# A change to a kernel

A Trainium2 kernel in raw Bass. Each change is traced through the code before it is run; then its result is given, and at the end why.

## The inputs

From the reference program:

~~~python
D_MODEL = 1024
BATCH = 1
SEQ = 512
DEPTH = 1
EPS = 1e-6
NEG = -1e30
A_HEADS = 8
A_KV_HEADS = 2
A_HEAD_DIM = 64
WINDOW = 128
BLOCK = 128
N_BUCKETS = 32
MAX_DISTANCE = 128
B_HEADS = 8
Q_LORA = 384
KV_LORA = 256
NOPE_DIM = 64
ROPE_DIM = 32
V_DIM = 64
ROPE_THETA = 10000.0
A_WIDTH = A_HEADS * A_HEAD_DIM
B_WIDTH = B_HEADS * V_DIM
MIX_WIDTH = A_WIDTH + B_WIDTH
IN_SPLITS = (A_WIDTH, A_KV_HEADS * A_HEAD_DIM, A_KV_HEADS * A_HEAD_DIM, Q_LORA, KV_LORA, ROPE_DIM)
IN_WIDTH = sum(IN_SPLITS)
N_EXPERTS = 16
EXPERT_FF = 1024
CAPACITY_FACTOR = 2
GRID_W = 64
CTX_LEN = 256
N_MIXERS = 2
A_HEADS_2 = 4
A_DK = 128
A_DV = 256
N_DIR = 2
CHUNK = 64
D_FF = 2816
A_PROJ = 2 * A_HEADS_2 * A_DK + A_HEADS_2 * A_DV + D_MODEL + 2 * N_DIR * A_HEADS_2
N_A = sum(1 for i in range(DEPTH) if i % N_MIXERS == 0)
N_B = DEPTH - N_A
_drawn_inputs = setup_inputs
def setup_inputs(seed=0):
    out = dict(first_inputs(seed))
    for name, value in second_inputs(seed + 1).items():
        if name != "x":
            out[name + "_2"] = value
    return out
def setup_inputs(seed=0):
    import zlib
    import numpy as np
    out = dict(_drawn_inputs(seed))
    spreads = {}
    factors = {'a_sink': 8.0,
     'b_mod_2': 3.183,
     'g_mix_2': 3.853,
     'g_ffn_2': 5.35,
     'a_head_gain_2': 8.0,
     'f_b_conv_2': 8.0}
    for name, (base, spread) in spreads.items():
        noise = np.random.default_rng([zlib.crc32(name.encode()), seed]).standard_normal(out[name].shape)
        drawn = base * np.exp(spread * noise) if base else spread * noise
        out[name] = __import__('jax').numpy.asarray(drawn.astype(out[name].dtype))
    for name, factor in factors.items():
        out[name] = (out[name] * factor).astype(out[name].dtype)
    return out
~~~

## The kernel

This version passes the check below. Parts that the changes do not touch are left out, as marked.

~~~python
from contextlib import ExitStack
import math
import numpy as np
import concourse.bass as bass
from concourse import mybir
F32 = mybir.dt.float32
F32R = mybir.dt.float32r
ALU = mybir.AluOpType
ACT = mybir.ActivationFunctionType
AX = mybir.AxisListType
P = 128
S = 512
D = 1024
NT = S // P
KD = D // P
HALF = 512
AH, AKV, AD = 8, 2, 64
CQ, CKV, ROPE, NOPE, VD = 384, 256, 32, 64, 64
BH, BW = 8, 96
QKW = (AH + AKV) * AD
ZR = AKV * AD + CQ + CKV + ROPE
ZCH = 480
# ... lines 23 to 37 left out
W_IN, W_QB, W_KVB, W_O = 0, 11520, 13824, 16384
XR = 24576
PERS = 28672
T16 = 33280
Z = 37376
QKV = 43136
SPARE = 51328
HC = 53192
WORDS = 55240
SHARED = {
    "pe_front": "pe_ln1 pe_vec pe_bvec pe_vec2 pe_xT pe_z pe_T",
    "pe_window": "pe_As pe_At pe_Ao pe_mod",
    "pe_latent": "pe_qb pe_kv pe_mc pe_bT pe_Bs pe_Bt pe_Bo pe_on",
# ... lines 51 to 53 left out
    "act_moe": "x_sil x_aT x_xe_a x_xT_a x_ye_a x_yhi cx_hh cx_wh cxe wg_hi gpc",
    "dve_moe": "x_selcur x_onehot x_GT x_xe_d x_xT_d x_gcol x_act x_ye_d x_ylo x_add cx_hl cx_wl wg_lo",
    "pe_mlstm": "pe_kr pe_rg pe_mb pe_Ms pe_St pe_Mo pe_yT pe_w2",
# ... lines 57 to 63 stand in the diff
    "act_mlstm": "cnh gb bb D C0 yf ym yn_a yT_h w2hi",
    "act_ffn": "cv1 cs gh whi hh fin_a",
    "pool_mlstm": "vone kp dmm qs yo",
    "pool_ffn": "hl gl_lo",
    "dve_stats": "rs1e rs1 stA stA_e stA_r stC_e stC_r st2r st2e st2i rO1 rO3 rs2e rs2 rs3e rs3 rsAe rsA rsMe rsM rs4e rs4 rs5h rs5e rs5",
# ... lines 69 to 76 stand in the diff
    "pe_ctx": "pe_hcT pe_vc",
    "dve_proj": "xs hT hT_m gsel0 gsel plo gl gc gabs lf bc cc mm bm Gr Mn cn ql v_d mcol Rb",
    "dve_mlstm": "cnl dm W Cs Mw3 Mw2 Mr yb yn yT_l w2lo x2m x2",
# ... lines 80 to 91 left out
    def inc(self, name, key=0, by=1):
        shared = SEM_OF.get(name, name)
        self.count[shared] = self.count.get(shared, 0) + by
        self.here[name, key] = self.count[shared]
        return self.sem(name), by
    def at(self, name, key=0):
        return self.sem(name), self.value(name, key)
# ... lines 99 to 124 left out
def program(nc, I, out, known):
# ... lines 126 to 129 left out
    with ctx:
        M = Marks(nc, ctx, known)
        inc, at = M.inc, M.at
        base = -(-nc.sbuf_base // 32) * 32
        SB = ctx.enter_context(nc.sbuf_tensor("sb", [P, WORDS], F32))
        def place(name, off, n, dtype):
            return nc.alloc_sbuf_tensor_at(name, [P, n], dtype, offset=base + 4 * off)
# ... lines 137 to 143 left out
        PS = ctx.enter_context(nc.psum_tensor("ps", [P, 8 * HALF], F32))
        def sb(off, *shape):
            n = int(np.prod(shape))
            v = SB[:, off:off + n]
            if len(shape) == 2:
                return v.rearrange("p (a b) -> p a b", a=shape[0])
            if len(shape) == 3:
                return v.rearrange("p (a b c) -> p a b c", a=shape[0], b=shape[1])
            return v
        def view(v, *shape):
            return v.rearrange("p (a b) -> p a b", a=shape[0])
        def bank(b, n=HALF):
            return PS[:, b * HALF:b * HALF + n]
# ... lines 157 to 166 left out
        tabq, tabk = small(4, 4, 16), small(4, 4, 16)
# ... lines 168 to 174 left out
        negB, sumB = small(32), small(32)
        mc = small(2, 48)
# ... lines 177 to 181 left out
        wg = view(place("gate_weights", where[0], KD * 16, F32)[:, :], KD)
# ... lines 183 to 192 left out
        modrow = small(3, HALF)
        vrow = small(2, P)
        csil = small(KD, 32)
        R_MOD = place("r_mod", MODROW, 3 * HALF, F32R)
# ... lines 197 to 206 stand in the diff
        junk = sb(QKV + 7168, D)
        zsq = sb(XR, NT, QKW)
# ... lines 209 to 214 stand in the diff
        pA = sb(XR, 8, 384)
        ptA = sb(T16 + 2048, 4, 384)
        oT = view(place("x_ot", T16, KD * S, F32)[:, :], KD)
        wo_hi, wo_lo = view(R_LOW[:, 0:KD * D], KD), view(R_MID[:, 4096:4096 + KD * D], KD)
        oT_hi = [R_LOW[:, 8192 + k * S:8192 + (k + 1) * S] for k in range(4)] \
            + [place(f"r_oh{k}", o, S, F32R)[:, :] for k, o in enumerate((Z + 4096, Z + 4608, Z + 5120, SPARE))]
        oT_lo = [R_TOP[:, k * S:(k + 1) * S] for k in range(KD)]
        qb = sb(QKV, NT, 768)
        kb = sb(QKV + 3072, NT, 768)
# ... lines 224 to 231 stand in the diff
        sumO = sb(10240, 2, S)
        sqG = sb(11264, 2, 256)
        rO = mxA[:, 0:8]
        h2 = sb(Z, NT, D)
        h2T = sb(QKV + 4096, 2, KD, P)
        g2row = sb(QKV + 6144, D)
        junk2 = sb(SPARE + 512, D)
        lpart = [sb(SPARE + 1536 + P * i, P) for i in range(2)]
        lsel = max8.rearrange("p a b -> p (a b)")
        wr_g = csil
        rows16 = sb(Z + 4096, 2, S)
        scan16, work = rows16[0:16, 0, :], rows16[0:16, 1, :]
        sel = sb(SPARE, S)[0:16, :]
        SLOT_AT = [RING + SLOT * n for n in range(12)] + [T16, T16 + SLOT]
# ... lines 246 to 381 left out
        bank_of = {}
        EXPERT_ORDER = [("g", 0), ("u", 0), ("g", 1), ("u", 1), ("y", 0), ("y", 1)]
        @block.tensor
        def _(pe):
# ... lines 386 to 392 left out
            def nb(key, *freed_by, banks=8):
                b = turn[0] % banks
                turn[0] += 1
                bank_of[key] = claim(b, *freed_by)
                return b
            def split_product(o, a_hi, a_lo, b_hi, b_lo, first, last):
                pe.matmul(o, a_hi, b_hi, start=first, stop=False)
                pe.matmul(o, a_hi, b_lo, start=False, stop=False)
                return pe.matmul(o, a_lo, b_hi, start=False, stop=last)
# ... lines 402 to 423 left out
            for half in range(2):
                if half:
                    pe.wait_ge(*at("vec_in", "last"))
                    pe.transpose(bank(nb("vec2", ("cols2", 0)), P), vrow[:, 1, :], ident).then_inc(*inc("pe_vec2"))
                for k in range(KD):
# ... lines 429 to 442 left out
                    for i in range(6):
# ... lines 444 to 448 left out
                        tok, col = slice(t * P, (t + 1) * P), slice(c * ZCH, (c + 1) * ZCH)
# ... lines 450 to 458 left out
            for j in range(10):
                freed = ("qT_" + "da"[j % 2], j) if j < 4 else ("kz", 3) if j == 4 else ("cT", j - 5)
                b = nb(("T", j), freed)
                for t in range(NT):
# ... lines 463 to 466 left out
                    src = zqk[:, t, j * P:(j + 1) * P] if j < 5 else zr[:, t, (j - 4) * P:(j - 3) * P]
# ... lines 468 to 475 left out
            def a_scores(b):
                n, g = divmod(b, 2)
                lo, hi = keys(n)
                for i in range(4):
                    h = 4 * g + i
                    x = nb(("As", b, i), ("As", (b, i)), banks=5)
                    r = slice(64 * (h % 2), 64 * (h % 2) + 64)
# ... lines 483 to 495 left out
            for r in range(3):
                claim(5 + r, ("modrow", r))
            pe.wait_ge(*at("csil"))
            for b in range(8):
                n, g = divmod(b, 2)
                lo, hi = keys(n)
# ... lines 502 to 508 stand in the diff
                    pe.wait_ge(*at("Ap", (b, i)))
                    for kk in range(nk):
                        tr = pe.transpose(bank(x)[:, kk * P:(kk + 1) * P], pA[:, 4 * (b % 2) + i, kk * P:(kk + 1) * P], ident)
                    tr.then_inc(*inc("pe_At", (b, i)))
                x = nb(("Ao", b), ("oTa", b), banks=5)
                for i0 in (0, 2):
                    for i in (i0, i0 + 1):
                        pe.wait_ge(*at("ptA_" + "da"[i % 2], (b, i)))
                    for kk in range(nk):
                        for i in (i0, i0 + 1):
                            o = PS[64 * (i % 2):64 * (i % 2) + 64, x * HALF + (i // 2) * P:x * HALF + (i // 2 + 1) * P]
# ... lines 520 to 543 stand in the diff
                    x = fixed(5 + r, ("mc", r), ("mc", r))
                    pe.wait_ge(*at("modrow", r))
                    for q in range(4):
                        tr = pe.transpose(bank(x)[:, q * P:(q + 1) * P], modrow[:, r, q * P:(q + 1) * P], ident)
# ... lines 548 to 551 left out
            def b_heads(h):
                for j, src in enumerate((qb, kb)):
                    x = fixed(5 + j, ("bT", h, j), (("ql_b", "kl_b")[j], h))
                    for t in range(NT):
                        tr = pe.transpose(PS[0:BW, x * HALF + t * P:x * HALF + (t + 1) * P], src[:, t, h * BW:(h + 1) * BW], ident)
                    tr.then_inc(*inc("pe_bT", (h, j)))
            def first_heads():
                for h in range(2):
                    for j in range(2):
                        fixed(2 * h + j, ("bT", h, j), (("ql_b", "kl_b")[j], h))
# ... lines 562 to 568 stand in the diff
                            tr = pe.transpose(PS[0:BW, x * HALF + t * P:x * HALF + (t + 1) * P], src[:, t, h * BW:(h + 1) * BW], ident)
                            if t == NT - 1:
                                tr.then_inc(*inc("pe_bT", (h, j)))
            def b_scores(u):
                h, n = b_unit(u)
                if u % 2 == 0:
                    pe.wait_ge(*at("ql_b", h))
                    pe.wait_ge(*at("kl_b", h))
                x = fixed(u % 3, ("Bs", u), ("Be", u))
                (q_hi, k_hi), (q_lo, k_lo) = qkT_hi[h % 4], qkT_lo[h % 4]
                c = slice(n * P, (n + 1) * P)
                split_product(bank(x), q_hi[:, c], q_lo[:, c], k_hi, k_lo, True, True).then_inc(*inc("pe_Bs", u))
            def b_values(g):
                x = fixed(7, ("Bo", g), ("oTb", g))
                for kk in range(NT):
                    for e in range(2):
# ... lines 585 to 587 left out
                        mm = pe.matmul(PS[64 * e:64 * e + 64, x * HALF:x * HALF + 256], vb[:, kk, h * VD:(h + 1) * VD],
                                       pT[g % 2][e][:, kk, :], start=(kk == 0), stop=(kk == NT - 1), skip_group_check=True)
                mm.then_inc(*inc("pe_Bo", g))
            def out_squares(i):
                x = fixed(7 if i else 4, ("on", i), ("rO1", i))
                pe.wait_ge(*(at("sumG", 7) if i else at("sumA", 3)))
# ... lines 594 to 602 left out
            for u in range(32):
# ... lines 604 to 606 left out
                pe.wait_ge(*at("Bp", u))
# ... lines 608 to 617 left out
            def out_product(t, part, hfs=(0, 1)):
                for hf in hfs:
                    x = nb(("wo", t, part, hf), ("x1", (t, part, hf)), banks=7)
                    tok, col = slice(t * P, (t + 1) * P), slice(hf * HALF, (hf + 1) * HALF)
                    for k in range(4 * part, 4 * part + 4):
                        if t == 0 and hf == 0:
                            pe.wait_ge(*at("wol", k))
                            pe.wait_ge(*at("oTl", k))
# ... lines 626 to 1135 left out
        def rotate(eng, buf, x1, x2, tabs, shape, name, key):
            n = int(np.prod(shape))
            tt = [buf[:, j * n:(j + 1) * n].rearrange("p (a c) -> p a c", a=shape[0]) for j in range(4)]
            for j, x in enumerate((x1, x2, x1, x2)):
                a = eng.tensor_tensor(tt[j], x, tabs[j], ALU.mult)
            a.then_inc(*inc(name + "_t", key))
            eng.wait_ge(*at(name + "_t", key))
            eng.tensor_tensor(x1, tt[0], tt[1], ALU.subtract)
            return eng.tensor_tensor(x2, tt[2], tt[3], ALU.add)
        @block.scalar
        def _(eng):
            act_ = nc.scalar.activation
            def copy(o, i_, scale=1.0, bias=0.0):
                return act_(o, i_, ACT.Identity, bias=bias, scale=scale)
# ... lines 1150 to 1173 left out
            def w_round(k):
                if k == 0:
                    for c in range(3):
                        col = slice(c * ZCH, (c + 1) * ZCH)
                        eng.wait_ge(*at(f"w_first{c}"))
                        copy(w_in_hi[:, 0, col], w_in[:, 0, col]).then_inc(*inc("wi_h", (0, c)))
# ... lines 1180 to 1189 left out
            for k in range(1, KD):
# ... lines 1191 to 1195 left out
                if k == 5:
                    eng.wait_ge(*at("bvec"))
                    eng.dma_start(bvec_dram, bvec[0:AH, :].unsqueeze(1).broadcast_to([AH, P, S])).then_inc(*inc("bvec_out", 0, 16))
# ... lines 1199 to 1244 left out
            def a_exp(b, parts):
                for i in parts:
# ... lines 1247 to 1250 left out
                    act_(t_, t_, ACT.Exp, bias=negA[:, x:x + 1], accum_out=sumA[:, x:x + 1]).then_inc(*inc("Ae", (b, i)))
                    if i == 3:
                        eng.wait_ge(*at("esA0", b))
                        act_(esA[:, 4 * b:4 * b + 4], esA[:, 4 * b:4 * b + 4], ACT.Exp).then_inc(*inc("Aes", b))
            def a_turned(b, i):
# ... lines 1256 to 1259 left out
                copy(ptA[:, i, 0:w], bank(bank_of["At", b, i], w)).then_inc(*inc("ptA_a", (b, i)))
            a_exp(0, range(4))
            for b in range(8):
# ... lines 1263 to 1274 left out
                act_(sqA[:, n % 2, 2 * g:2 * g + 2, :], bank(bank_of["Ao", b], 256).rearrange("p (a q) -> p a q", a=2),
                     ACT.Square).then_inc(*inc("sqA", b))
                for e in range(2):
# ... lines 1278 to 1302 stand in the diff
                act_(st2[:, :, t, :], st2[:, :, t, :], ACT.Sqrt).then_inc(*inc("st2s", t))
            def b_q(h):
                if h >= 4:
                    eng.wait_ge(*at("pe_Bs", 8 * (h // 2 - 2) + 7))
                for j, (name, col) in enumerate((("qh", qcolB[0:BW, :]), ("kh", col2[0:BW, C_BKN:C_BKN + 1]))):
                    eng.wait_ge(*at("pe_bT", (h, j)))
                    x = bank_of["bT", h, j]
                    copy(qkT_hi[h % 4][j], PS[0:BW, x * HALF:(x + 1) * HALF], scale=col).then_inc(*inc(name, h))
            def b_exp(u):
                if u >= 4:
                    eng.wait_ge(*at("pe_Bt", u - 4))
                eng.wait_ge(*at("negB", u))
                act_(pB[u % 4], bank(bank_of["Bs", u]), ACT.Exp, bias=negB[:, u:u + 1],
                     accum_out=sumB[:, u:u + 1]).then_inc(*inc("Be", u))
            def b_out(g):
                eng.wait_ge(*at("pe_Bo", g))
                if g >= 4:
                    eng.wait_ge(*at("sumG", g - 2))
# ... lines 1321 to 1333 left out
            for r in range(3):
                eng.wait_ge(*at("pe_mod", 15))
                copy(modrow[:, r, :], bank(5 + r)).then_inc(*inc("modrow", r))
# ... lines 1337 to 1375 left out
            def context_cols(ks):
                for k in ks:
                    eng.wait_ge(*at("pe_hcT", k // 2))
                    o = k % 2 * CTXN
                    act_(hcT[:, k, :], bank(bank_of["hcT", k // 2])[:, o:o + CTXN], ACT.Identity, scale=gsc[:, k:k + 1],
                         bias=mc[:, 1, k:k + 1]).then_inc(*inc("hcT", k))
# ... lines 1382 to 1491 left out
            for t in range(NT):
# ... lines 1493 to 1495 left out
                act_(sb(T16, D), x_res[:, t, :], ACT.Square, accum_out=ssq[:, 8 + t:9 + t]).then_inc(*inc("ssq3", t))
# ... lines 1497 to 1503 left out
            def h_cols(k):
                eng.wait_ge(*at("pe_hT", k))
                act_(hT_x[k], bank(bank_of["hT", k]), ACT.Identity, scale=gs1[:, k:k + 1], bias=mc[:, 0, k:k + 1]).then_inc(*inc("hT_a", k))
# ... lines 1507 to 1707 left out
        def _(eng):
# ... lines 1709 to 1716 left out
            def x_rest(half, ks):
                for k in ks:
                    eng.wait_ge(*at("xT_h", (half, k | 1)))
                    c = slice(half * 256, (half + 1) * 256)
                    ve.scalar_tensor_tensor(xT_lo[k][:, c], bank(xT_bank(half, k))[:, (k % 2) * 256:(k % 2 + 1) * 256],
                                            col1[:, C_LN1 + k:C_LN1 + k + 1], xT_hi[k][:, c].bitcast(F32),
                                            ALU.mult, ALU.subtract).then_inc(*inc("xT_l", (half, k)))
            def w_rest(k):
                for c in range(1 if k else 3):
                    col = slice(0, 3 * ZCH) if k else slice(c * ZCH, (c + 1) * ZCH)
                    eng.wait_ge(*at("wi_h", (k, c)))
                    ve.tensor_tensor(w_in_lo[:, k, col], w_in[:, k, col], w_in_hi[:, k, col].bitcast(F32),
                                     ALU.subtract).then_inc(*inc("wi_l", (k, c)))
# ... lines 1730 to 1746 left out
            for t in range(NT):
# ... lines 1748 to 1770 left out
                ve.tensor_tensor(v, v, st[:, t, 0:10].unsqueeze(2).broadcast_to([P, 10, AD]), ALU.mult).then_inc(*inc("zqk", t))
# ... lines 1772 to 1779 left out
            ve.tensor_tensor(kr, kr, st[:, :, 12:13].broadcast_to([P, NT, ROPE]), ALU.mult).then_inc(*inc("kr0"))
# ... lines 1781 to 1783 left out
            for j in range(5):
                eng.wait_ge(*at("pe_T", 5 + j))
                ve.tensor_scalar(cqT[:, j, :], bank(bank_of["T", 5 + j]), col1[:, C_CQ + j:C_CQ + j + 1], None, ALU.mult).then_inc(*inc("cT", j))
# ... lines 1787 to 1809 left out
            for b in range(8):
# ... lines 1811 to 1813 left out
                x = slice(4 * b, 4 * b + 4)
                eng.wait_ge(*at("Aes", b))
# ... lines 1816 to 1829 left out
                if b % 2 == 0 and b:
                    sum_a(b // 2 - 1)
# ... lines 1832 to 1840 stand in the diff
                ve.tensor_reduce(st2[:, 0, t, :], v[:, :, 0:NOPE], AX.X, ALU.add)
                ve.tensor_reduce(st2[:, 2, t, :], v[:, :, NOPE:BW], AX.X, ALU.add)
# ... lines 1843 to 1850 stand in the diff
                                 ALU.add).then_inc(*inc("st2r", t))
                eng.wait_ge(*at("st2r", t))
                mean_eps(st2[:, 0:2, t, :], st2[:, 0:2, t, :], NOPE)
                mean_eps(st2[:, 2, t, :], st2[:, 2, t, :], ROPE).then_inc(*inc("st2e", t))
            def l_norm(t):
# ... lines 1856 to 1858 left out
                q3, k3 = (v[:, t, :].rearrange("p (h w) -> p h w", w=BW) for v in (qb, kb))
                for j, (o, n) in enumerate(((q3[:, :, 0:NOPE], NOPE), (k3[:, :, 0:NOPE], NOPE), (q3[:, :, NOPE:BW], ROPE))):
                    a = ve.tensor_tensor(o, o, st2[:, j, t, :].unsqueeze(2).broadcast_to([P, BH, n]), ALU.mult)
                a.then_inc(*inc("qkn", t))
            def l_rotate(t):
                q3 = qb[:, t, :].rearrange("p (h w) -> p h w", w=BW)
                eng.wait_ge(*at("qkn", t))
# ... lines 1866 to 1878 stand in the diff
            def mod_cols():
                for r in range(3):
                    eng.wait_ge(*at("pe_mc", r))
                    src = bank(bank_of["mc", r]).rearrange("p (q j w) -> p j q w", q=4, j=4)
                    for v in range(2):
                        a = ve.tensor_tensor(mc[:, v, 16 * r:16 * r + 16].rearrange("p (j q) -> p j q", j=4), src[:, :, :, v],
                                             col1[:, C_BMOD + 16 * r:C_BMOD + 16 * r + 16].rearrange("p (j q) -> p j q", j=4), ALU.add)
                    a.then_inc(*inc("mc", r))
                eng.wait_ge(*at("mc", 2))
                for o, sc, g in ((gs1, mc[:, 0, 8:16], C_GMIX), (gsc, mc[:, 1, 8:16], C_GMIX), (gs2, mc[:, 0, 32:40], C_GFFN)):
                    a = ve.scalar_tensor_tensor(o, sc, 1.0, col1[:, g:g + 8], ALU.add, ALU.mult)
                a.then_inc(*inc("gcols"))
            def b_rest(h):
                for j, (name, col) in enumerate((("q", qcolB[0:BW, :]), ("k", col2[0:BW, C_BKN:C_BKN + 1]))):
                    eng.wait_ge(*at(name + "h", h))
                    x = bank_of["bT", h, j]
                    ve.scalar_tensor_tensor(qkT_lo[h % 4][j], PS[0:BW, x * HALF:(x + 1) * HALF], col,
                                            qkT_hi[h % 4][j].bitcast(F32), ALU.mult, ALU.subtract).then_inc(*inc(name + "l_b", h))
            def b_max(u):
                eng.wait_ge(*at("pe_Bs", u))
                ve.tensor_reduce(negB[:, u:u + 1], bank(bank_of["Bs", u]), AX.X, ALU.max, negate=True).then_inc(*inc("negB", u))
            def o_rest(k):
                eng.wait_ge(*at("oTh", k))
                ve.tensor_tensor(oT_lo[k], oT[:, k, :], oT_hi[k].bitcast(F32), ALU.subtract).then_inc(*inc("oTl", k))
            def wo_rest(k):
                eng.wait_ge(*at("woh", k))
                ve.tensor_tensor(wo_lo[:, k, :], w_o[:, k, :], wo_hi[:, k, :].bitcast(F32), ALU.subtract).then_inc(*inc("wol", k))
            def sum_b(g):
                o = sumO[:, 1, g % 2 * 256:(g % 2 + 1) * 256]
                eng.wait_ge(*at("sqG", g))
                if g >= 4:
                    eng.wait_ge(*at("sumG", g - 2))
                ve.tensor_tensor(o, o, sqG[:, g % 2, :], ALU.add).then_inc(*inc("sumG", g))
# ... lines 1912 to 1915 left out
            def b_normalise(u):
                eng.wait_ge(*at("Be", u))
                ve.reciprocal(sumB[:, u:u + 1], sumB[:, u:u + 1]).then_inc(*inc("Brec", u))
                eng.wait_ge(*at("Brec", u))
                ve.tensor_scalar(pB[u % 4], pB[u % 4], sumB[:, u:u + 1], None, ALU.mult).then_inc(*inc("Bp", u))
# ... lines 1921 to 1956 left out
            def h2_rest(t):
                eng.wait_ge(*at("h2hi", t))
                ve.tensor_tensor(h2lo[t][:, :], h2[:, t, :], h2hi[t][:, :].bitcast(F32), ALU.subtract).then_inc(*inc("h2lo", t))
# ... lines 1960 to 2002 left out
            ve.tensor_tensor(tmp64, lgt, rs[:, 4:8].unsqueeze(2).broadcast_to([P, NT, 16]), ALU.mult).then_inc(*inc("lgw"))
# ... lines 2004 to 2006 left out
            ve.tensor_tensor(tmp64, tmp64, sm4[:, 0:4].unsqueeze(2).broadcast_to([P, NT, 16]), ALU.subtract).then_inc(*inc("lgm"))
# ... lines 2008 to 2012 left out
            ve.tensor_tensor(aff, tmp64, sm4[:, 4:8].unsqueeze(2).broadcast_to([P, NT, 16]), ALU.mult).then_inc(*inc("aff"))
# ... lines 2014 to 2023 left out
            ve.tensor_tensor_scan(scan16, ones[0:16, 0:1].broadcast_to([16, S]), sel, 0.0, ALU.mult, ALU.add).then_inc(*inc("slots"))
# ... lines 2025 to 2029 left out
            def choose(i):
# ... lines 2031 to 2038 left out
                ve.tensor_copy(selcur.rearrange("p (e c) -> p e c", e=2),
                               ident[0:16, 2 * i:2 * i + 2].unsqueeze(2).broadcast_to([16, 2, CAP])).then_inc(*inc("x_selcur", i))
# ... lines 2041 to 2067 left out
            def context_rest(p):
                eng.wait_ge(*at("cx_wh", p))
                ve.tensor_tensor(cx_lo[:, :], cx_raw[:, :], cx_hi[:, :].bitcast(F32), ALU.subtract).then_inc(*inc("cx_wl", p))
# ... lines 2071 to 2075 left out
            for i in range(PAIRS):
                if i == CX_FROM:
                    eng.wait_ge(*at("cx_hh"))
                    ve.tensor_tensor(hc_lo[:, :], hc_x[:, :], hc_hi[:, :].bitcast(F32), ALU.subtract).then_inc(*inc("cx_hl"))
# ... lines 2080 to 2085 left out
                if i == PAIRS - 1:
                    eng.wait_ge(*at("wg_hi"))
                    ve.tensor_tensor(wg_lo, wg, wg_hi.bitcast(F32), ALU.subtract).then_inc(*inc("wg_lo"))
# ... lines 2089 to 2103 left out
                for hf in range(2):
                    s_ = slice(hf * HALF, (hf + 1) * HALF)
                    eng.wait_ge(*at("x_yhi", (i, hf)))
                    ve.scalar_tensor_tensor(yelo[:, s_], ye[:, s_], gcol[:, i % 2:i % 2 + 1], yehi[:, s_].bitcast(F32),
                                            ALU.mult, ALU.subtract).then_inc(*inc("x_ylo", (i, hf)))
# ... lines 2109 to 2124 left out
            def rest_of_proj(n):
                eng.wait_ge(*at("phi", n))
                ve.tensor_tensor(p_lo(n), p_raw(n), p_hi(n).bitcast(F32), ALU.subtract).then_inc(*inc("plo", n))
# ... lines 2128 to 2153 left out
            def add_gate_bias(name, lo, n):
                eng.wait_ge(*at("pe_" + name))
                x = bank_of[name] * HALF
                for q in range(4):
                    d = q % 2
                    src = PS[32 * q:32 * q + 4, x:x + n]
# ... lines 2160 to 2177 left out
                ve.tensor_tensor_scan(TM, CC, CC, 0.0, ALU.max, ALU.max).then_inc(*inc("mm"))
# ... lines 2179 to 2202 left out
            def m_exponents(h):
# ... lines 2204 to 2207 left out
                for d in range(2):
                    eng.wait_ge(*at("bb", (h, d)))
                    ve.tensor_tensor(decay[h][:, d, :].rearrange("p (n t) -> p n t", n=NT),
                                     ccol[:, :, d, h:h + 1].broadcast_to([P, NT, P]),
                                     bank(bank_of["mb", h, d]).rearrange("p (n t) -> p n t", n=NT), ALU.subtract).then_inc(*inc("dm", (h, d)))
# ... lines 2213 to 2225 left out
            for n, (kind, j) in enumerate(PROJ):
# ... lines 2227 to 2245 left out
                if (kind, j) == ("v", 3):
# ... lines 2247 to 2252 left out
                    ve.tensor_tensor(Mn_lo, Mn, Mn_hi.bitcast(F32), ALU.subtract).then_inc(*inc("cnl"))
# ... lines 2254 to 2287 left out
            def y_rest(k):
                eng.wait_ge(*at("yT_h", k))
                ve.scalar_tensor_tensor(yT_lo[k], bank(bank_of["yT", k]), col2[:, C_HG + k:C_HG + k + 1], yT_hi[k].bitcast(F32),
                                        ALU.mult, ALU.subtract).then_inc(*inc("yT_l", k))
# ... lines 2292 to 2318 left out
            def rest_of_w2(i):
                for half in range(2):
                    c = slice(half * 2048, (half + 1) * 2048)
                    eng.wait_ge(*at("w2hi", (i, half)))
                    ve.tensor_tensor(wo2_lo[i][:, c], wo2_raw[i][:, c], wo2_hi[i][:, c].bitcast(F32), ALU.subtract).then_inc(*inc("w2lo", (i, half)))
# ... lines 2324 to 2339 left out
            def rest_of_piece(q):
                for half in range(2):
# ... lines 2342 to 2345 left out
                    ve.tensor_tensor(w_lo(q, o, 2048), w_raw(q, o, 2048), w_hi(q, o, 2048).bitcast(F32), ALU.subtract).then_inc(*inc("wlo", (q, half)))
            rest_of_piece(0)
            def gated_add(src, g, t, hf, name, key):
# ... lines 2349 to 2352 left out
                ve.tensor_tensor(conv[:, hf, :], src, ga_b[:, g, c], ALU.mult).then_inc(*inc(name + "m", key))
# ... lines 2354 to 2361 left out
            def f_cols(a):
                cols = slice(256 * a, 256 * a + 256)
                for k in range(KD):
                    eng.wait_ge(*at("pe_hF", (a, k // 2)))
                    src = bank(bank_of["hF", a, k // 2])[:, k % 2 * 256:k % 2 * 256 + 256]
                    ve.tensor_scalar(hF_x[k][:, cols], src, gs2[:, k:k + 1], mc[:, 0, 24 + k:25 + k],
                                     ALU.mult, ALU.add).then_inc(*inc("hF_d", (a, k)))
                for k in range(1, KD, 2):
                    eng.wait_ge(*at("hh", (a, k)))
                    ve.tensor_tensor(hF_lo[k][:, cols], hF_x[k][:, cols], hF_hi[k][:, cols].bitcast(F32), ALU.subtract).then_inc(*inc("hm", (a, k)))
# ... lines 2372 to 2422 left out
        def _(eng):
# ... lines 2424 to 2437 left out
            for q in range(4):
                eng.dma_start(v2[C_BG:C_BG + 1, 32 * q:32 * q + 4], I["a_b_gate_2"][:, 4 * q:4 * q + 4]).then_inc(*inc("vec_in", "last", 16))
# ... lines 2440 to 2445 stand in the diff
            eng.tensor_tensor(wr_g[:, :, 0:16], wr, col2[:, C_LN2:C_LN2 + 8].unsqueeze(2).broadcast_to([P, KD, 16]), ALU.mult).then_inc(*inc("wr_g"))
            eng.wait_ge(*at("wr_g"))
            eng.wait_ge(*at("modrow", 2))
            eng.wait_ge(*at("pe_mc", 2))
            eng.wait_ge(*at("bmod_in"))
            for r, j4, i in GATE_AT:
                row = modrow[32 * j4:32 * j4 + 1, r, :]
# ... lines 2453 to 2456 left out
            eng.tensor_tensor(p_lo(0), p_raw(0), p_hi(0).bitcast(F32), ALU.subtract).then_inc(*inc("plo0"))
            for k in range(0, KD, 2):
                eng.wait_ge(*at("hT_h", k))
                eng.tensor_tensor(hT_lo[k], hT_x[k], hT_hi[k].bitcast(F32), ALU.subtract).then_inc(*inc("hT_l", k))
# ... lines 2461 to 2465 left out
            def m_scaled_keys(h):
                if h >= 2:
                    eng.wait_ge(*at("pe_St", (h - 2, 1, 3)))
                for d in range(2):
                    eng.tensor_tensor(kp[h % 2][:, d, 0:NCT, :], krc[:, :, h * MDK:(h + 1) * MDK],
                                      acol[:, 0:NCT, d, h:h + 1].broadcast_to([P, NCT, MDK]), ALU.mult)
                    eng.tensor_tensor(kp[h % 2][:, d, NCT:5, :], kr[:, h, d:d + 3, :],
                                      acol[:, NCT + d:5 + d, d, h:h + 1].broadcast_to([P, 3, MDK]), ALU.mult).then_inc(*inc("kp", (h, d)))
# ... lines 2474 to 2503 left out
            for a in range(2):
                cols = slice(256 * a, 256 * a + 256)
                for k in range(0, KD, 2):
                    eng.wait_ge(*at("hh", (a, k)))
                    eng.tensor_tensor(hF_lo[k][:, cols], hF_x[k][:, cols], hF_hi[k][:, cols].bitcast(F32), ALU.subtract).then_inc(*inc("hl", (a, k)))
            for f in range(NF):
                eng.wait_ge(*at("gh", f))
                eng.tensor_tensor(g_lo(f), conv[:, f % 3, :], g_hi(f).bitcast(F32), ALU.subtract).then_inc(*inc("gl_lo", f))
        @block.sync
        def _(sp):
# ... lines 2514 to 2518 left out
            for c in range(3):
                col = slice(c * ZCH, (c + 1) * ZCH)
                sp.dma_start(w_in[:, 0, col], wv[:, 0, col]).then_inc(*inc(f"w_first{c}", 0, 16))
            for j in range(1, 5):
                k = slice(W_PART[j], W_PART[j + 1])
# ... lines 2524 to 2527 left out
                if j == 1:
                    sp.dma_start(modrow[0:32, 0:2, :].rearrange("p a b -> p (a b)"), I["const_b"][0:32, :]).then_inc(*inc("hot_in", 0, 16))
                    sp.dma_start(relb[0:32, :], I["rel_bias"]).then_inc(*inc("relb_in", 0, 16))
            sp.wait_ge(*at("bvec_out"))
            sp.dma_start(bias, bass.AP(bvec_dram.tensor, P - 1, [[S - 1, P], [P * S, AH], [1, 384]])).then_inc(*inc("bias_in", 0, 16))
# ... lines 2533 to 2541 stand in the diff
                sp.dma_start(w_mod[m % 5], wm[:, m // 2, (m % 2) * 3072:(m % 2 + 1) * 3072]).then_inc(*inc(f"w_mod{m % 5}", m, 16))
            sp.wait_ge(*at("pe_mod", 14))
# ... lines 2544 to 2572 left out
            sp.dma_start(g2row, I["ln2_g"].broadcast_to([P, D])).then_inc(*inc("g2_in", 0, 16))
# ... lines 2574 to 2589 left out
            for r, j4, i in GATE_AT:
                sp.dma_start(gate_dram[i // 2:i // 2 + 1, (i % 2) * HALF:(i % 2 + 1) * HALF], modrow[32 * j4:32 * j4 + 1, r, :]).then_inc(*inc("gate_out", 0, 16))
# ... lines 2592 to 2608 left out
            def context_load(p):
                lo = (512, 768, 1536, 1792)[p]
                sp.dma_start(view(cx_raw[:, :], KD), aw[:, :, lo:lo + 256]).then_inc(*inc("cx_in", p, 16))
# ... lines 2612 to 2625 left out
            def piece(n):
# ... lines 2627 to 2633 left out
                else:
                    f0 = 4 * PIECES[n - 8][1]
                    nf = min(4, NF - f0)
                    sp.dma_start(view(w_raw(n - 8), 4)[:, 0:nf, :], dwn[:, f0:f0 + nf, :]).then_inc(*inc(f"big{n % 3}", n, 16))
# ... lines 2638 to 2654 left out
            for i in range(2):
                sp.dma_start(view(wo2_raw[i], KD), ow[:, :, i * HALF:(i + 1) * HALF]).then_inc(*inc(f"w2_in{i}", 0, 16))
# ... lines 2657 to 2659 left out
            for g in range(2):
                sp.dma_start(ga_b[:, g, :], gate_dram[g:g + 1, :].broadcast_to([P, D])).then_inc(*inc("ga_in", 0, 16))
            sp.dma_start(gfin, I["g_final_2"].rearrange("(a n) -> a n", a=1).broadcast_to([P, D])).then_inc(*inc("gfin_in", 0, 16))
# ... lines 2663 to 2691 left out
~~~

## The check

Each version is built for the chip and then run in the instruction-level simulator with its race detector on. The run must end, and the outputs must be finite and agree with the reference within bounds. A version can fail by a data race, a semaphore race, a deadlock, NaN or inf, wrong values, a read of memory that it has not written, or a refusal by the build. The simulator fills memory that was never written with NaN and refuses most reads of bytes that still belong to an earlier tile.

## Change 1, to the kernel above

~~~diff
--- before.py
+++ after.py
@@ -57,7 +57,7 @@
     "pe_ffn": "pe_hF pe_up pe_dn",
     "act_stats": "ssq1 rs1s sqBq sqBk st2s sqA sqG rO2 ssq2 rs2s ssq3 rs3s rsAs rsMs ssq4 rs4s ssq5 rs5s",
     "act_front": "warm csil xT_h wi_h z_a zsqA zsqC stA_s stC_s zc qT_a kz",
-    "act_window": "Ae Aes ptA_a oTa modrow",
+    "act_window": "Ae Aes ptA_a oTa modrow cqh wqh wkvh",
     "act_latent": "woh oTh qb_a kv_a kr_ready qh kh Be ptB oTb",
     "act_router": "h2T_a lpe h2hi lge affT",
     "act_proj": "xn_a hT_a gpl hT_h phi gexp gln kl v_a kr acol floor osig",
@@ -69,8 +69,9 @@
     "dve_setup": "csil0 ones cols0 cols cols2 bvec qcols",
     "dve_front": "xT_l wi_l z_d zqk qT_d cT",
     "dve_window": "As negA esA0 Aden Arec Ap ptA_d sumA",
-    "dve_latent": "wol oTl qb_d kv_d kr0 krr_t krr qkn qrr_t qk mc gcols sumG ql_b kl_b negB Brec Bp",
+    "dve_latent": "wol oTl kv_d kr0 krr_t krr qkn qrr_t qk mc gcols sumG ql_b kl_b negB Brec Bp",
     "dve_router": "lsel x1 rs2h h2 h2T_d h2lo lgw lgx lgm lgs lgr aff topk sel slots pos posT",
+    "pool_latent": "cql wql wkvl qkp_t qkp",
     "pool_proj": "plo0 hT_l g0",
     "dve_ctx": "rsce rsc",
     "act_ctx": "ssqc rscs xc hcT vc",
@@ -197,10 +198,12 @@
         assert where[0] <= T16, where[0] - T16
         hot, outside, bvec = modrow[:, 0, :], modrow[:, 1, :], modrow[:, 2, :]
         w_in, w_in_lo, w_in_hi = (view(v[:, 0:KD * 1440], KD) for v in (RAW, R_LOW, R_MID))
-        w_qb = sb(W_QB, 3, 768)
-        w_kvb = sb(W_KVB, 2, 1024)
+        w_qb = view(place("raw_qb", W_QB, 3 * 768, F32)[:, :], 3)
+        w_kvb = view(place("raw_kvb", W_KVB, 2 * 1024, F32)[:, :], 2)
         w_o = view(place("raw_o", W_O, KD * D, F32)[:, :], KD)
         w_mod = [sb(o, 3072) for o in (0, 3072, 6144, W_O, W_O + 3072)]
+        wqb_lo, wkvb_lo, wqb_hi, wkvb_hi = (view(place(f"r_{n}", o, k * w, F32R)[:, :], k) for n, o, k, w in (
+            ("wql", W_QB, 3, 768), ("wkl", W_KVB, 2, 1024), ("wqh", SPARE, 3, 768), ("wkh", W_O + 6144, 2, 1024)))
         x_res = sb(XR, NT, D)
         xT_hi = [place(f"r_xhi{k}", T16 + k * S, S, F32R) for k in range(KD)]
         xT_lo = [place(f"r_xlo{k}", QKV + k * S, S, F32R) for k in range(KD)]
@@ -209,6 +212,8 @@
         zqk = sb(Z, NT, QKW)
         zr = sb(Z + NT * QKW, NT, ZR)
         cqT = sb(Z, 5, S)
+        cq_lo = [place(f"r_cql{j}", Z + j * S, S, F32R)[:, :] for j in range(5)]
+        cq_hi = [place(f"r_cqh{j}", o, S, F32R)[:, :] for j, o in enumerate([SPARE + 2304 + j * S for j in range(3)] + [XR + 3072, XR + 3072 + S])]
         qTa = sb(QKV, 4, S)
         kz = sb(QKV + 2048, 2, S)
         bias = sb(QKV + 4096, AH, 384)
@@ -224,8 +229,8 @@
         vb = sb(QKV + 6144, NT, 512)
         pB = [sb(o, S) for o in (SPARE, SPARE + S, SPARE + 2 * S, Z + 4096)]
         pT = [[sb(XR + 2048 * g + 1024 * e, NT, 256) for e in range(2)] for g in range(2)]
-        sqB = [sb(XR + 2560, 1280), sb(XR + 1024, 1280)]
-        rope_t = sb(XR, 4 * 128)
+        sqB = [sb(XR + 512, 1280), sb(XR + 1792, 1280)]
+        rope_t, rope_p = sb(XR, 4 * 128), sb(T16 + 3584, 4 * 128)
         qkT_hi, qkT_lo = ([[place(f"r_{part}{j}{h}", o + 1024 * n + 512 * j, S, F32R)[0:BW, :] for j in range(2)]
                            for h, o in enumerate((Z, Z + 2048, RING + 6 * SLOT, RING + 7 * SLOT))] for n, part in enumerate(("bh", "bl")))
         sqA = sb(9216, 2, 4, P)
@@ -502,7 +507,7 @@
                 nk = hi - lo + 1
                 if b < 7:
                     a_scores(b + 1)
-                for m in range(max(0, 2 * b - 1), min(2 * b + 1, 12)):
+                for m in range(max(0, 2 * b - 1), min(2 * b + 1, 11)):
                     mod_half(m)
                 for i in range(4):
                     x = nb(("At", b, i), ("ptA_" + "da"[i % 2], (b, i)), banks=5)
@@ -520,24 +525,29 @@
                             mm = pe.matmul(o, zr[:, lo + kk, g * AD:(g + 1) * AD], ptA[:, i, kk * P:(kk + 1) * P],
                                            start=(kk == 0), stop=(kk == nk - 1), skip_group_check=True)
                 mm.then_inc(*inc("pe_Ao", b))
-            pe.wait_ge(*at("cT", 4))
-            pe.wait_ge(*at("w_qb"))
-            pe.wait_ge(*at("w_kvb"))
             turn[0] = 0
             for t in range(NT):
                 for c in range(2):
-                    x = nb(("qb", t, c), ("qb_" + "ad"[c], t), banks=5)
+                    x = nb(("qb", t, c), ("qb_a", (t, c)), banks=5)
+                    tok, col = slice(t * P, (t + 1) * P), slice(c * 384, (c + 1) * 384)
                     for k in range(3):
-                        mm = pe.matmul(bank(x, 384), cqT[:, k, t * P:(t + 1) * P], w_qb[:, k, c * 384:(c + 1) * 384],
-                                       start=(k == 0), stop=(k == 2))
+                        if t == 0 and c == 0:
+                            pe.wait_ge(*at("cql", k))
+                            pe.wait_ge(*at("wql", k))
+                        mm = split_product(bank(x, 384), cq_hi[k][:, tok], cq_lo[k][:, tok], wqb_hi[:, k, col], wqb_lo[:, k, col],
+                                           k == 0, k == 2)
                     mm.then_inc(*inc("pe_qb", (t, c)))
                 for c in range(2):
-                    x = nb(("kv", t, c), ("kv_" + "ad"[c], t), banks=5)
+                    x = nb(("kv", t, c), *((("kv_a", (t, 0)),), (("kv_a", (t, 1)), ("kv_d", t)))[c], banks=5)
+                    tok, col = slice(t * P, (t + 1) * P), slice(c * HALF, (c + 1) * HALF)
                     for k in range(2):
-                        mm = pe.matmul(bank(x), cqT[:, 3 + k, t * P:(t + 1) * P], w_kvb[:, k, c * HALF:(c + 1) * HALF],
-                                       start=(k == 0), stop=(k == 1))
+                        if t == 0 and c == 0:
+                            pe.wait_ge(*at("cql", 3 + k))
+                            pe.wait_ge(*at("wkvl", k))
+                        mm = split_product(bank(x), cq_hi[3 + k][:, tok], cq_lo[3 + k][:, tok], wkvb_hi[:, k, col], wkvb_lo[:, k, col],
+                                           k == 0, k == 1)
                     mm.then_inc(*inc("pe_kv", (t, c)))
-            for m in (12, 13):
+            for m in (11, 12, 13):
                 mod_half(m)
             def turn_mod():
                 for r in range(3):
@@ -562,7 +572,7 @@
                 for t in range(NT):
                     if t == NT - 1:
                         mod_half(14)
-                    pe.wait_ge(*at("qk", t))
+                    pe.wait_ge(*at("qk" if t == NT - 1 else "qkp", t))
                     for h in range(2):
                         for j, src in enumerate((qb, kb)):
                             x = bank_of["bT", h, j]
@@ -1278,25 +1288,39 @@
                     a = copy(oT[:, 2 * g + e, n * P:(n + 1) * P], bank(bank_of["Ao", b])[:, e * P:(e + 1) * P],
                              scale=col1[:, C_OA + 2 * g + e:C_OA + 2 * g + e + 1])
                 a.then_inc(*inc("oTa", b))
+                if 0 < b < 6:
+                    eng.wait_ge(*at("cT", b - 1))
+                    copy(cq_hi[b - 1], cqT[:, b - 1, :]).then_inc(*inc("cqh", b - 1))
+                if b == 5:
+                    eng.wait_ge(*at("w_qb"))
+                    for k in range(3):
+                        copy(wqb_hi[:, k, :], w_qb[:, k, :]).then_inc(*inc("wqh", k))
+                if b == 6:
+                    eng.wait_ge(*at("w_kvb"))
+                    for k in range(2):
+                        copy(wkvb_hi[:, k, :], w_kvb[:, k, :]).then_inc(*inc("wkvh", k))
             eng.wait_ge(*at("krr"))
             eng.wait_ge(*at("As", (7, 3)))
             copy(kb.rearrange("p t (h w) -> p t h w", w=BW)[:, :, :, NOPE:BW],
                  zr[:, :, 768:800].unsqueeze(2).broadcast_to([P, NT, BH, ROPE])).then_inc(*inc("kr_ready"))
             for t in range(NT):
                 s_ = sqB[t % 2]
-                eng.wait_ge(*at("pe_qb", (t, 0)))
-                copy(qb[:, t, 0:384], bank(bank_of["qb", t, 0], 384)).then_inc(*inc("qb_a", t))
-                eng.wait_ge(*at("qb_d", t))
-                eng.wait_ge(*at("qb_a", t))
+                for c in range(2):
+                    eng.wait_ge(*at("pe_qb", (t, c)))
+                    copy(qb[:, t, c * 384:(c + 1) * 384], bank(bank_of["qb", t, c], 384)).then_inc(*inc("qb_a", (t, c)))
+                eng.wait_ge(*at("qb_a", (t, 1)))
                 if t >= 2:
                     eng.wait_ge(*at("st2r", t - 2))
                 act_(s_[:, 0:768], qb[:, t, :], ACT.Square).then_inc(*inc("sqBq", t))
                 eng.wait_ge(*at("pe_kv", (t, 0)))
                 src = bank(bank_of["kv", t, 0]).rearrange("p (h w) -> p h w", w=P)
                 copy(kb[:, t, 0:384].rearrange("p (h w) -> p h w", w=BW)[:, :, 0:NOPE], src[:, :, 0:NOPE])
-                copy(vb[:, t, 0:256].rearrange("p (h w) -> p h w", w=VD), src[:, :, NOPE:P]).then_inc(*inc("kv_a", t))
+                copy(vb[:, t, 0:256].rearrange("p (h w) -> p h w", w=VD), src[:, :, NOPE:P]).then_inc(*inc("kv_a", (t, 0)))
+                eng.wait_ge(*at("pe_kv", (t, 1)))
+                copy(vb[:, t, 256:512].rearrange("p (h w) -> p h w", w=VD),
+                     bank(bank_of["kv", t, 1]).rearrange("p (h w) -> p h w", w=P)[:, :, NOPE:P]).then_inc(*inc("kv_a", (t, 1)))
                 eng.wait_ge(*at("kv_d", t))
-                eng.wait_ge(*at("kv_a", t))
+                eng.wait_ge(*at("kv_a", (t, 0)))
                 act_(s_[:, 768:1280].rearrange("p (h w) -> p h w", w=NOPE),
                      kb[:, t, :].rearrange("p (h w) -> p h w", w=BW)[:, :, 0:NOPE], ACT.Square).then_inc(*inc("sqBk", t))
                 eng.wait_ge(*at("st2e", t))
@@ -1832,9 +1856,6 @@
             eng.wait_ge(*at("kr0"))
             rotate(ve, rope_t, kr[:, :, 0:16], kr[:, :, 16:32], [tabk[:, j, :, :] for j in range(4)], (NT, 16), "krr", 0).then_inc(*inc("krr"))
             sum_a(3)
-            def l_queries(t):
-                eng.wait_ge(*at("pe_qb", (t, 1)))
-                ve.tensor_copy(qb[:, t, 384:768], bank(bank_of["qb", t, 1], 384)).then_inc(*inc("qb_d", t))
             def l_query_sums(t):
                 eng.wait_ge(*at("sqBq", t))
                 v = sqB[t % 2][:, 0:768].rearrange("p (h w) -> p h w", w=BW)
@@ -1843,8 +1864,7 @@
             def l_keys(t):
                 eng.wait_ge(*at("pe_kv", (t, 1)))
                 src = bank(bank_of["kv", t, 1]).rearrange("p (h w) -> p h w", w=P)
-                ve.tensor_copy(kb[:, t, 384:768].rearrange("p (h w) -> p h w", w=BW)[:, :, 0:NOPE], src[:, :, 0:NOPE])
-                ve.tensor_copy(vb[:, t, 256:512].rearrange("p (h w) -> p h w", w=VD), src[:, :, NOPE:P]).then_inc(*inc("kv_d", t))
+                ve.tensor_copy(kb[:, t, 384:768].rearrange("p (h w) -> p h w", w=BW)[:, :, 0:NOPE], src[:, :, 0:NOPE]).then_inc(*inc("kv_d", t))
             def l_key_sums(t):
                 eng.wait_ge(*at("sqBk", t))
                 ve.tensor_reduce(st2[:, 1, t, :], sqB[t % 2][:, 768:1280].rearrange("p (h w) -> p h w", w=NOPE), AX.X,
@@ -1866,13 +1886,10 @@
                 rotate(ve, rope_t, q3[:, :, NOPE:NOPE + 16], q3[:, :, NOPE + 16:BW],
                        [tabq[:, j, t, :].unsqueeze(1).broadcast_to([P, BH, 16]) for j in range(4)], (BH, 16), "qrr", t).then_inc(*inc("qk", t))
             for t in range(NT):
-                l_queries(t)
                 if t:
                     l_norm(t - 1)
                 l_query_sums(t)
                 l_keys(t)
-                if t:
-                    l_rotate(t - 1)
                 l_key_sums(t)
             l_norm(3)
             l_rotate(3)
@@ -2440,6 +2457,20 @@
             eng.dma_start(gq.rearrange("p a b -> p (a b)"), I["b_qr_g"].broadcast_to([P, ROPE])).then_inc(*inc("rope_in", 0, 16))
             eng.dma_start(gk.rearrange("p a b -> p (a b)"), I["b_kr_g"].broadcast_to([P, ROPE])).then_inc(*inc("rope_in", 0, 16))
             eng.dma_start(sink, I["a_sink"].broadcast_to([P, AH])).then_inc(*inc("rope_in", 0, 16))
+            for j in range(5):
+                eng.wait_ge(*at("cqh", j))
+                eng.tensor_tensor(cq_lo[j], cqT[:, j, :], cq_hi[j].bitcast(F32), ALU.subtract).then_inc(*inc("cql", j))
+            for k in range(3):
+                eng.wait_ge(*at("wqh", k))
+                eng.tensor_tensor(wqb_lo[:, k, :], w_qb[:, k, :], wqb_hi[:, k, :].bitcast(F32), ALU.subtract).then_inc(*inc("wql", k))
+            for k in range(2):
+                eng.wait_ge(*at("wkvh", k))
+                eng.tensor_tensor(wkvb_lo[:, k, :], w_kvb[:, k, :], wkvb_hi[:, k, :].bitcast(F32), ALU.subtract).then_inc(*inc("wkvl", k))
+            for t in range(NT - 1):
+                q3 = qb[:, t, :].rearrange("p (h w) -> p h w", w=BW)
+                eng.wait_ge(*at("qkn", t))
+                rotate(eng, rope_p, q3[:, :, NOPE:NOPE + 16], q3[:, :, NOPE + 16:BW],
+                       [tabq[:, j, t, :].unsqueeze(1).broadcast_to([P, BH, 16]) for j in range(4)], (BH, 16), "qkp", t).then_inc(*inc("qkp", t))
             eng.wait_ge(*at("wr_in"))
             eng.wait_ge(*at("cols2"))
             eng.wait_ge(*at("pe_mod", 15))
@@ -2533,9 +2564,10 @@
             wm = I["w_mod_2"].rearrange("a (k p) n -> p (a k) n", p=P)
             sp.wait_ge(*at("pe_z", (3, 2)))
             for m in range(16):
-                if m == 14:
+                if m == 11:
                     sp.dma_start(w_qb, I["w_qb"].rearrange("a (k p) n -> p (a k) n", p=P)).then_inc(*inc("w_qb", 0, 16))
                     sp.dma_start(w_kvb, I["w_kvb"].rearrange("a (k p) n -> p (a k) n", p=P)).then_inc(*inc("w_kvb", 0, 16))
+                if m == 14:
                     sp.dma_start(wr, I["w_router"].rearrange("a (k p) n -> p (a k) n", p=P)).then_inc(*inc("wr_in", 0, 16))
                 if m >= 5:
                     sp.wait_ge(*at("pe_mod", m - 5))
~~~

### Trace

1. The diff, in order.
 - SHARED: `cqh wqh wkvh` join `act_window`. `qb_d` leaves `dve_latent`. A new `pool_latent` holds `cql wql wkvl qkp_t qkp`.
 - Views: `w_qb` and `w_kvb` become placed F32 tensors. F32R lo halves lie on the same words, with hi halves at SPARE and W_O+6144.
 - `cq_lo` lies on `cqT`. `cq_hi` is at SPARE+2304 and XR+3072.
 - `sqB` moves, and `rope_p` is added at T16+3584.
 - PE: mod halves 11 to 13 come after the latent products, the products become three-term splits, and the freeing keys change. `first_heads` waits `qkp` for t below 3.
 - ACT: hi copies enter the window loop. It now copies both halves of qb and the V half of kv bank (t,1).
 - DVE: `l_queries`, half of `l_keys` and three rotations are removed.
 - Pool: lo subtractions and rotations 0 to 2 are added.
 - SP: `w_qb` and `w_kvb` load at m == 11.

2. Space. `wqh` is 51328 to 53632 and `cq_hi[0..2]` is 53632 to 55168, under WORDS = 55240. These cross HC at 53192. Does HC hold live data then? Its 2048 words fit `hcT`, and `hcT` columns are written with `bias=mc[:, 1, ...]`, which needs `mc`, produced after `pe_mod` 15 and so after the products. The lines that name HC's owner are left out, so nothing printed shows a clash.

3. Other overlaps. `wkh` is 22528 to 24576. The last `w_mod` slot ends at W_O+6144 = 22528, so they touch without overlap. `w_o` reaches 24576, but SP waits `pe_mod` 14 after the w_mod loop, and `mod_half(14)` is issued behind all products; the Trainium skill says matmuls complete in program order. `pA` ends at XR+3072, where `cq_hi[3]` begins. `sqB` covers XR+512 to XR+3072 and `rope_t` XR to XR+512. `ptA` ends at T16+3584, where `rope_p` begins, and `rope_p` ends at T16+4096. It shares words with `oT` block 7, which `b_out` writes only after PE passed `qkp`. Closed. `pB` overlaps `wqh`, but `b_exp(0)` follows `negB` from `pe_Bs`, which PE issues after the products.

4. Who writes the new operands first? `cq_hi[b-1]` is written by ACT for b = 1..5 after `cT` b-1. Pool then waits `cqh` j and writes `cq_lo[j]` over `cqT` elementwise at identical addresses. PE waits `cql` k and `wql` k (0..2), then `cql` 3, 4 and `wkvl` 0, 1, all at t = 0, c = 0. A lo increment implies its hi copy, since Pool waited for it. All operands are SBUF, so Pool is legal here. Closed.

5. Mod order and deadlock. The range now yields b=0: 0; b=1: 1, 2; b=5: 9, 10; b=6 and 7: none. Then come 11, 12, 13. SP at m = 10 waits `pe_mod` 5, run at b = 3, and then issues `w_qb` without a wait. ACT blocks on `w_qb` at b = 5, after PE could reach b = 3, so no cycle arises. `w_mod` 15 waits `pe_mod` 10, which is in the window. Closed.

6. Semaphores. Each shared group keeps one producing engine: `qb_a`, `kv_a` on ACT, `kv_d` on DVE, `qkp` on Pool. Is a removed `qb_d` wait still needed? ACT now copies both qb halves and waits `qb_a` (t,1) before the square. `l_query_sums` waits `sqBq`. Left-out lines could name an old `kv_a` key; no printed line does.

7. Rotations on Pool. For t = 0, 1, 2 Pool waits `qkn` t, does four products, waits `qkp_t`, and finishes with `qkp`. PE waits `qkp` for t below 3 and `qk` for t = 3. Could PE read `kb` or `vb` too early? `qkn` t is issued after the normalisation, so keys are ready. The last `vb` write, `kv_a` (t,1), precedes `st2s` t on ACT's strict FIFO. Reuse of `rope_p` stays inside the same partitions, hence inside the same Pool core. Closed.

8. Latent banks. With `turn[0] = 0` and five banks, t = 0 uses 0 to 3 and t = 1 uses 4, 0, 1, 2. For kv (t,1) the freeing pair is `("kv_a", (t, 1)), ("kv_d", t)`, so two engines read that bank. At t = 0 it is bank 3. DVE: `eng.wait_ge(*at("pe_kv", (t, 1)))`, then `tensor_copy` of `src[:, :, 0:NOPE]`. ACT: `eng.wait_ge(*at("pe_kv", (t, 1)))`, then the copy of `[:, :, NOPE:P]`. Does anything put one behind the other?

9. Tracing both queues. ACT issues `sqBq` t, waits `pe_kv` (t,0), makes two copies from that bank, waits `pe_kv` (t,1), makes the V copy, and only afterwards waits `kv_d` t. DVE waits `sqBq` t, makes two reductions, waits `pe_kv` (t,1), and copies the keys; it never waits `kv_a` (t,1). The ACT wait on `kv_d` sits behind the ACT read, so it does not order it. No order exists for any t from 0 to 3.

10. Is disjointness in columns enough? The Trainium skill (PSUM) says two engines on one bank and quadrant at once collide, reads against reads included, even at disjoint columns, and return wrong data. Both reads here cover all 128 partitions. Before the diff DVE alone read bank (t,1) and ACT alone read (t,0). Elsewhere the banks that `x_rest` and `b_rest` read are serialised: `x_rest` waits `xT_h` at `k | 1`, and `b_rest` waits `qh`.

11. Can they meet in time? After `sqBq`, by the skill's VectorE row, two reductions of 512 and 256 elements take about 900 ns. By its ScalarE PSUM row, two 256-element copies take about 700 ns, and then the V copy runs some 350 ns. If `pe_kv` (t,1) is already up, the windows overlap; if it arrives last, it releases both engines together.

12. Weighing. The memory moves, hi/lo handovers, mod order and rotations all close on printed lines. What remains is the unordered ACT and DVE read of kv bank (t,1), which recurs on each of four trips with likely overlap. The forecast is a PSUM bank conflict reported as a race. The remaining doubt is whether the detector reports two reads.

Verdict before the run: it fails with a data race (chance of passing: 17 in 100).

### Result

The version failed with a data race.

~~~text
PsumBankConflict: PSUM bank conflict (core 0): Activation READ(ps) and the earlier DVE READ(ps) both use PSUM bank 3, partitions 0-31, and nothing orders them: the earlier instruction is DVE instruction #242 and engine Activation is only synchronized with DVE instructions through #238.
Prior Instruction I-9290 : DVE TensorCopy wait:S[pe_latent]>=4 out=[dt.float32@sb_set+46592:[[55240, 128], [96, 4], [1, 64]]] in=[dt.float32@ps_set+1536:[[4096, 128], [128, 4], [1, 64]]]  update:S[dve_latent]++1
Current Instruction I-7625 : ACT Activation wait:S[pe_latent]>=4 out=[dt.float32@sb_set+49536:[[55240, 128], [1, 256]]] in=[dt.float32@ps_set+1600:[[4096, 128], [128, 4], [1, 64]], 0, 1, 0] func=ActivationFunctionType.Identity  update:S[act_latent]++1
~~~

## Trying a fix

Steps 8 to 10 found this. I-9290 is DVE's key copy in `l_keys`; I-7625 is ACT's V copy. Both wait `pe_latent` at 4, `pe_kv` (0,1), and read bank 3. ACT's `kv_d` wait comes after its read, so it must move ahead.

~~~diff
--- before.py
+++ after.py
@@ -1318,7 +1318,7 @@
                 copy(vb[:, t, 0:256].rearrange("p (h w) -> p h w", w=VD), src[:, :, NOPE:P]).then_inc(*inc("kv_a", (t, 0)))
                 eng.wait_ge(*at("pe_kv", (t, 1)))
+                eng.wait_ge(*at("kv_d", t))
                 copy(vb[:, t, 256:512].rearrange("p (h w) -> p h w", w=VD),
                      bank(bank_of["kv", t, 1]).rearrange("p (h w) -> p h w", w=P)[:, :, NOPE:P]).then_inc(*inc("kv_a", (t, 1)))
-                eng.wait_ge(*at("kv_d", t))
                 eng.wait_ge(*at("kv_a", (t, 0)))
                 act_(s_[:, 768:1280].rearrange("p (h w) -> p h w", w=NOPE),
~~~

On all four trips ACT now reads bank (t,1) only after DVE's key copy has completed. No cycle arises: before `kv_d` t, DVE needs `sqBq` t and earlier ACT results, all issued ahead of the moved wait, and never `kv_a` (t,1). No space or count changes. The remaining risk is a later fault that the first one hid, such as the crossing of HC by `wqh` and `cq_hi`, whose owner is not printed. Chance of passing: 72 in 100.

The patched version failed with a data race.

~~~text
RaceCondition: Single-core race (core 0)
WRITE(sb) without proper synchronization with prior op READ(sb) which is Pool instruction #38, but this WRITE is only synchronized with Pool instructions through #37.
Prior Instruction I-11097 :  PL TensorTensor wait:S[pool_latent]>=11 out=[dt.float32@sb_set+43200:[[55240, 128], [96, 8], [1, 16]]] in=[dt.float32@sb_set+36864:[[55240, 128], [1, 128]], dt.float32@sb_set+36992:[[55240, 128], [1, 128]]] op=AluOpType.subtract 
Current Instruction I-11100 :  PL TensorTensor wait:S[dve_latent]>=7 out=[dt.float32@sb_set+36864:[[55240, 128], [1, 128]]] in=[dt.float32@sb_set+43968:[[55240, 128], [96, 8], [1, 16]], dt.float32@sb_set+29336:[[55240, 128], [0, 8], [1, 16]]] op=AluOpType.mult 
~~~

### A second try, on top of the first

The first fault is gone; another, hidden behind it, shows in change 1's Pool rotations. I-11097 is `rotate`'s subtract at t = 0, reading `rope_p` words 36864 (T16+3584) and 36992. Its wait for 11 counts five `cql`, three `wql`, two `wkvl` and the first `qkp_t`. I-11100 is the first product at t = 1: it reads `qb` at 43968, 768 words on, and overwrites 36864. It waits only for `qkn` 1. Pool has waited for its products through #37, never for the subtract, #38. Step 7 argued from cores and missed that wait. A repair must order each trip after the previous trip's `qkp`, whose increment rides on the add behind the subtract. The printed DVE `rope_t` trips, `krr` and t = 3, are separated by waits.

~~~diff
--- before.py
+++ after.py
@@ -2470,4 +2470,6 @@
                 q3 = qb[:, t, :].rearrange("p (h w) -> p h w", w=BW)
                 eng.wait_ge(*at("qkn", t))
+                if t:
+                    eng.wait_ge(*at("qkp", t - 1))
                 rotate(eng, rope_p, q3[:, :, NOPE:NOPE + 16], q3[:, :, NOPE + 16:BW],
                        [tabq[:, j, t, :].unsqueeze(1).broadcast_to([P, BH, 16]) for j in range(4)], (BH, 16), "qkp", t).then_inc(*inc("qkp", t))
~~~

For t = 1 and 2 Pool now waits for the `qkp` of the trip before, 12 and then 14 on `pool_latent`, so both readers of `rope_p` are done before it is overwritten. The awaited increment is an earlier Pool instruction's, so no deadlock arises, and no count or address moves. Later code is not yet exercised: the reuse of `rope_p` by `oT` block 7 and HC's left-out owner are the remaining risks. Chance of passing: 77 in 100.

The patched version passed the check.

The run confirms both repairs: the moved `kv_d` wait and the `qkp` wait together pass the check; the patched version was not run on a chip. Each wait removes the fault that its message reports. Given up are the overlap of ACT's V copy with DVE's key copy and that of successive Pool rotations. The pass reports no clash at HC, whose owner is still not printed.

## Why change 1 failed

The deciding rule comes from the Trainium skill's PSUM page: two engines on one bank and quadrant at the same time collide, disjoint columns and read-read pairs included. Before the change DVE alone read kv bank (t, 1). A chip would be harmed too where the reads overlap: the page gives a `PSUM_COLLISION` error and mostly wrong data for colliding readers.

The second fault has another rule, which comes from the check's own message: Pool's issue order does not count as ordering an overwrite of `rope_p` after an earlier Pool read; a wait or an explicit drain must cover the reader. On trn2 a Q7 core starts its next Pool instruction when it has finished its share of the one before, and both instructions cover all 128 partitions, so the same core reads and then overwrites each word. The runs therefore show that the check needs the `qkp` wait; they do not show that a chip would lose data without it. Before the change all the rotations ran on DVE. Between one `l_rotate` call and the next, `l_key_sums` waited for `st2r`, an increment that DVE makes after the earlier rotation, so the reuse of `rope_t` was covered. The change moved three rotations to Pool and carried over no such wait between trips.

The trace in hindsight. The forecast was right. Steps 8 to 10 decided it and hold. Recounted: banks 0 to 3 at t = 0; 51328 + 2304 = 53632; reductions (58 + 512)/0.96 + (58 + 256)/0.96 ≈ 921 ns; two ACT copies 2 × (172 + 256)/1.2 ≈ 713 ns. The result settles step 12's doubt: the detector does report two reads. The message shows bank 3 only; the conflict on the other three trips was not run in the failing version.

Step 7 is wrong to close the reuse of `rope_p`: the run after the first try reports a race there at t = 1. Step 12 is therefore wrong that the rotations close, and that the kv bank is all that remains. Its "all close on printed lines" is also false because step 2 (owner of HC), step 3 (the load of `w_o`) and step 7 (the wait inside `l_norm`) rested partly on left-out lines. The patched version passed, so no fault showed there. None of this affected the verdict.

To carry over. When a change moves part of a PSUM bank's evacuation to another engine, look for a wait that orders the two engines' accesses to every 32-partition quadrant of that bank that both touch. Disjoint columns, a shared wait on the producer, and a free that waits for both readers do not order them. When a loop that reuses a scratch buffer moves to another engine, look also for the wait that covered the reuse between trips.
